# A change to a kernel

A Trainium2 kernel in raw Bass. Each change is traced through the code before it is run; then its result is given, and at the end why.

## The inputs

From the reference program:

~~~python
D_MODEL = 1024
BATCH = 1
SEQ = 256
DEPTH = 1
GRID_W = 64
CTX_LEN = 256
RMS_EPS = 1e-6
N_MOD = 6
NA_HEADS = 8
NA_HEAD_DIM = 64
NA_WIDTH = NA_HEADS * NA_HEAD_DIM
WIN_ROWS = 8
WIN_COLS = 16
NA_QCB = 16
NA_KCB = 32
HG_HEADS = 4
HG_DK = 128
HG_DV = 128
HG_KEY_WIDTH = HG_HEADS * HG_DK
HG_WIDTH = HG_HEADS * HG_DV
HG_CHUNK = 64
GQA_Q_HEADS = 8
GQA_KV_HEADS = 2
GQA_HEAD_DIM = 64
GQA_Q_WIDTH = GQA_Q_HEADS * GQA_HEAD_DIM
GQA_KV_WIDTH = GQA_KV_HEADS * GQA_HEAD_DIM
GQA_BLOCK = 128
ROPE_THETA = 10000.0
N_BRANCHES = 3
BRANCH_W = 512
N_GROUPS = 4
EXPERTS_PER_GROUP = 4
N_EXPERTS = N_GROUPS * EXPERTS_PER_GROUP
TOP_K = 2
EXPERT_HIDDEN = 512
IN_SPLITS = (NA_WIDTH, NA_WIDTH, NA_WIDTH,
             HG_KEY_WIDTH, HG_KEY_WIDTH, HG_KEY_WIDTH, HG_WIDTH, HG_WIDTH,
             GQA_Q_WIDTH, GQA_KV_WIDTH, GQA_KV_WIDTH,
             D_MODEL, D_MODEL, D_MODEL)
kernel_name = 'hybrid_na_hgrn2_gqa_hmoe_dit'
_drawn_inputs = setup_inputs
def setup_inputs(seed: int = 0) -> dict:
    key = jax.random.key(seed)
    ks = iter(jax.random.split(key, 32))
    d = D_MODEL
    def nrm(shape, s):
        return jax.random.normal(next(ks), shape, jnp.float32) * s
    return {
        'x': nrm((BATCH, SEQ, d), 1.0),
        'c': nrm((BATCH, d), 1.0),
        'ctx': nrm((BATCH, CTX_LEN, d), 1.0),
        'c_ctx': nrm((d,), 1.0),
        'w_ada': nrm((DEPTH, d, N_MOD * d), 0.5 * d ** -0.5),
        'b_ada': nrm((DEPTH, N_MOD * d), 0.02),
        'g_mix': 1.0 + nrm((DEPTH, d), 0.1),
        'g_ffn': 1.0 + nrm((DEPTH, d), 0.1),
        'w_in': nrm((DEPTH, d, IN_COLS), d ** -0.5),
        'na_rpb': nrm((DEPTH, NA_HEADS, 2 * WIN_ROWS - 1, 2 * WIN_COLS - 1), 0.1),
        'hg_lb_logits': nrm((DEPTH, 2, HG_KEY_WIDTH), 1.0),
        'hg_norm_g': 1.0 + nrm((DEPTH, HG_DV), 0.1),
        'gqa_qnorm_g': 1.0 + nrm((DEPTH, GQA_HEAD_DIM), 0.1),
        'gqa_knorm_g': 1.0 + nrm((DEPTH, GQA_HEAD_DIM), 0.1),
        'w_branch': nrm((DEPTH, N_BRANCHES, BRANCH_W, d), BRANCH_W ** -0.5),
        'w_out': nrm((DEPTH, d, d), d ** -0.5),
        'w_group_router': nrm((DEPTH, d, N_GROUPS), d ** -0.5),
        'b_group_router': nrm((DEPTH, N_GROUPS), 0.01),
        'w_expert_router': nrm((DEPTH, d, N_EXPERTS), d ** -0.5),
        'b_expert_router': nrm((DEPTH, N_EXPERTS), 0.01),
        'w_exp_gate': nrm((DEPTH, N_EXPERTS, d, EXPERT_HIDDEN), d ** -0.5),
        'w_exp_up': nrm((DEPTH, N_EXPERTS, d, EXPERT_HIDDEN), d ** -0.5),
        'w_exp_down': nrm((DEPTH, N_EXPERTS, EXPERT_HIDDEN, d), EXPERT_HIDDEN ** -0.5),
        'g_final': 1.0 + nrm((d,), 0.1),
    }
def setup_inputs(seed=0):
    import zlib
    import numpy as np
    out = dict(_drawn_inputs(seed))
    spreads = {}
    factors = {'b_ada': 3.642,
     'g_mix': 2.972,
     'na_rpb': 8.0,
     'hg_norm_g': 4.031,
     'gqa_qnorm_g': 8.0,
     'gqa_knorm_g': 8.0,
     'b_group_router': 53.874,
     'b_expert_router': 64.0,
     'g_ffn': 4.481}
    for name, (base, spread) in spreads.items():
        noise = np.random.default_rng([zlib.crc32(name.encode()), seed]).standard_normal(out[name].shape)
        drawn = base * np.exp(spread * noise) if base else spread * noise
        out[name] = jnp.asarray(drawn.astype(out[name].dtype))
    for name, factor in factors.items():
        out[name] = (out[name] * factor).astype(out[name].dtype)
    return out
~~~

## The kernel

This version passes the check below. Parts that the changes do not touch are left out, as marked.

~~~python
import numpy as np
import concourse.bass as bass
from concourse import mybir
from concourse.alu_op_type import AluOpType as ALU
from contextlib import ExitStack
F32 = mybir.dt.float32
I32 = mybir.dt.int32
I8 = mybir.dt.int8
U32 = mybir.dt.uint32
ACT = mybir.ActivationFunctionType
AX = mybir.AxisListType
P = 128
D = 1024
KD = D // P
L = 256
# ... lines 16 to 21 left out
HGH = 4
# ... lines 23 to 37 left out
FRONT = ["ff", "fb", "hq", "hg", "nq", "hi", "nk", "nv", "gq", "gkv"]
# ... lines 39 to 43 left out
RING_SLOTS = (3, 4, 5, 6, 7, 0, 9, 8, 1, 2)
LAP = 2 * len(RING_SLOTS) + 3
# ... lines 46 to 49 left out
SLOT_OF = [n % FSLOTS for n in range(len(FRONT))]
USES = [len([n for n in range(1, len(FRONT)) if SLOT_OF[n] == s]) for s in range(FSLOTS)]
MIXES = 4
# ... lines 53 to 66 stand in the diff
    if name in ("ff", "fb"):
        n = 4
    elif name[:2] in ("br",):
# ... lines 70 to 73 left out
FILLS = [f for g in FRONT if g[:3] != "out" for f in group_fills(g)]
# ... lines 75 to 79 left out
POOLED = (6, 7, 8, 9, 4, 5, 10, 11)
LOOP_SUMS = 6
PARTS = 4
PART_K = KD // PARTS
PARTS_BEHIND = {name: range(4 * i, 4 * i + 4) for i, name in enumerate(("hq", "hg", "nq", "hi", "nk", "nv"))}
PARTS_BEHIND["gq"], PARTS_BEHIND["gate0"] = range(24, 26), range(26, 32)
def fill_no(name, i=0):
    return [f[:2] for f in FILLS].index((name, i))
def multiplied(name):
    return max(n for n, f in enumerate(FILLS) if f[0] == name) + 1
def emptied(n):
    who = FILLS[n][2]
# ... lines 92 to 103 stand in the diff
SHARED += [(f"lev{v}", i) for v in range(LEVELS) for i in range(NT)] + [("s0", i) for i in range(2)]
SHARED += [("lev8", i) for i in range(2)] + [("o", i) for i in range(2)] + [("osq", i) for i in range(2)]
def ada_in_step(i):
    return [POOLED[i]] if 0 <= i < LOOP_SUMS else []
for _i in range(STEPS):
    SHARED += [("ada", g) for g in ada_in_step(_i)]
    if _i == GQA_TURN:
        SHARED += [("gqT", 0), ("gqT", 1), ("gkT", 0)]
    SHARED += [("pT", 2 * _i), ("pT", 2 * _i + 1)]
def shared_no(name, i=0):
    return SHARED.index((name, i))
def build(nc, d):
    ctx = ExitStack()
    with ctx:
        TOTAL = 56470
        sb = ctx.enter_context(nc.sbuf_tensor("sb", [P, TOTAL], F32))
        banks = [ctx.enter_context(nc.psum_tensor(f"bank{i}", [P, 512], F32)) for i in range(8)]
        proj = banks[0:3]
        part_bank = {2: banks[5], 6: banks[2], 7: banks[6], 5: banks[7]}
# ... lines 123 to 126 left out
        def at(start, *dims):
            n = int(np.prod(dims))
            v = sb[:, start:start + n]
            if len(dims) == 2:
                v = v.rearrange("p (a b) -> p a b", b=dims[1])
            if len(dims) == 3:
                v = v.rearrange("p (a b c) -> p a b c", b=dims[1], c=dims[2])
            return v
# ... lines 135 to 147 left out
        gkv = at(A0 + 11264, 4, 256)
        B0 = A0 + 3 * SLOT
        hT = at(B0, KD, 2 * L)
        F0 = B0 + 4096
        T_lat = at(F0, 8, L)
        forget = at(F0, 2, 8, L)
        ada_mix.append(at(F0, KD, 512))
# ... lines 155 to 160 stand in the diff
        gates = at(F0 + 2048, 3 * KD, L)
        o_sb, o_tmp = at(F0, 4, L), at(F0 + 1024, 4, L)
        b_rows = at(F0, 2, 512)
        C0 = F0 + 8192
# ... lines 165 to 170 left out
        AT = at(C0 + 4096, 4, 512)
# ... lines 172 to 188 left out
        gq = at(C0 + 10240, NT, 512)
# ... lines 190 to 225 left out
        sums = keep(32)
# ... lines 227 to 240 left out
        passes_f = keep(1)
        slot_weight = keep(LAST)
# ... lines 243 to 248 stand in the diff
        ada_sum = {g: at(F0 + 4096 + 512 * i, 512) for i, g in enumerate(ROW_GROUPS)}
        ada_sum.update({10: at(C0, 512), 11: at(C0 + 512, 512)})
# ... lines 251 to 253 left out
        places = [[p[:, 512 * b:512 * b + 512] for b in range(4)]
                  for p in places + [spare.rearrange("p t d -> p (t d)"), tables_half]]
        places.append([q[:, 512 * b:512 * b + 512] for q in (at(C0 + 4096, SLOT // 4), quarter) for b in range(2)])
# ... lines 257 to 264 left out
        def sem(name):
            return ctx.enter_context(nc.semaphore(name))
# ... lines 267 to 274 left out
        place_in = [sem(f"place_in{i}") for i in range(LAP)]
        pass_in = [sem(f"pass_in{m}") for m in range(3)]
        ada_in, ada_part_used, ada_summed = [sem("ada_in0"), sem("ada_in1")], sem("ada_part_used"), sem("ada_summed")
        fill_ready = sem("fill_ready")
        out_by = {"act": sem("fill_out_act"), "dve": sem("fill_out_dve"), "sums": sem("fill_out_sums")}
        shared_ready, shared_out = sem("shared_ready"), sem("shared_out")
        rms_ready, rms_root, c_ready = sem("rms_ready"), sem("rms_root"), sem("c_ready")
        h_ready = sem("h_ready")
        sums_ready = sem("operand_sums_ready")
        part_ready, part_copied = sem("part_products_ready"), sem("part_products_copied")
# ... lines 285 to 326 left out
        def wait_emptied(eng, n):
            who, count_ = emptied(n)
            eng.wait_ge(out_by[who], count_)
        def w_part(name, fh, kh):
            w = slot[SLOT_OF[FRONT.index(name)]].rearrange("p (k f) -> p k f", f=512)
            return w[:, 4 * kh:4 * kh + 4, 256 * fh:256 * fh + 256]
# ... lines 333 to 345 stand in the diff
            first, n = u % LAP, 512 * len(b)
            if first < 2 * len(RING_SLOTS):
                start = 2048 * (first % 2) + 512 * b[0]
                return slot[RING_SLOTS[first // 2]][:, start:start + n]
            if first == LAP - 3:
                return spare.rearrange("p t d -> p (t d)")[:, 512 * b[0]:512 * b[0] + n]
            if first == LAP - 2:
# ... lines 353 to 363 left out
        def _(sp):
            def load_blocks(u, b):
                n, kind, h, e = u // 12, u // 4 % 3, u // 2 % 2, u % 2
                row = d["expert_w"][6 * n + 3 * e + kind, :, 2048 * h + 512 * b[0]:2048 * h + 512 * (b[-1] + 1)]
                sp.dma_start(blocks_of(u, b), row).then_inc(place_in[u % LAP], 16)
            def load_unit(u):
                if in_parts(u):
                    load_blocks(u, (0, 1))
                    load_blocks(u, (2, 3))
                else:
                    load_blocks(u, (0, 1, 2, 3))
# ... lines 375 to 385 left out
            for i in range(4):
                sp.dma_start(hT[:, 2 * i:2 * i + 2, :], d["xcT"][:, 2 * i:2 * i + 2, :]).then_inc(x_in[i], 16)
# ... lines 388 to 394 left out
            for n, name in enumerate(FRONT):
                if name == "ff":
                    continue
                if earlier(n):
                    sp.wait_ge(fill_ready, multiplied(FRONT[earlier(n)[-1]]))
                if name == "gate5":
                    sp.wait_ge(pv_out, 2)
                    load_both(0)
# ... lines 403 to 410 stand in the diff
                    sp.wait_ge(gqa_ready, 1)
                    load_unit(LAP - 2)
                    sp.wait_ge(shared_out, shared_no("pT", 2 * STEPS - 1) + 1)
                    sp.wait_ge(pv_out, 4)
                    load_both(2)
                cols = SLOT // 2 if name == "gkv" else SLOT
                s = SLOT_OF[n]
                sp.dma_start(slot[s][:, 0:cols], d["front_w"][n, :, 0:cols]).then_inc(w_in_[s], 16)
                if name == "hq":
                    sp.wait_ge(ones_set, 1)
                    for q in range(2 * NT):
# ... lines 422 to 428 stand in the diff
                        sp.wait_ge(ada_part_used, q - 1)
                    sp.dma_start(ada_part[q % 2], d["ada_w"][q, :, :]).then_inc(ada_in[q % 2], 16)
                if name == "gate2":
# ... lines 432 to 438 stand in the diff
            load_both(5)
            load_both(6)
            sp.wait_ge(out_by["dve"], 12)
# ... lines 442 to 453 left out
            for u in range(LAP + 2, LOADS):
                if (u - LAP) % 2 == 0:
                    wait_half_used((u - LAP) // 2)
# ... lines 457 to 475 left out
        def _(pool):
            steps = [0]
            def link(ins):
                steps[0] += 1
                ins.then_inc(p_step, 1)
                pool.wait_ge(p_step, steps[0])
            pool.wait_ge(small_in, 16)
            for c_, s_, g in ((qcos, qsin, "gqn"), (kcos, ksin, "gkn")):
# ... lines 484 to 486 left out
                last = pool.tensor_tensor(s_, sm("sin"), gs, ALU.mult)
            last.then_inc(g_tab, 1)
# ... lines 489 to 491 left out
            pool.tensor_tensor(x_sums[2], x_part(1, 0), x_sums[1], ALU.subtract)
            pool.tensor_tensor(x_sums[3], x_part(1, 1), x_part(0, 1), ALU.subtract).then_inc(sums_ready, 1)
            def weight_sums(name):
                s = w_sums[name]
                g = FRONT.index(name)
                pool.wait_ge(w_in_[SLOT_OF[g]], 16 * len([m for m in earlier(g) + [g] if m]))
                if name == "nk":
# ... lines 499 to 511 stand in the diff
            pool.wait_ge(c_ready, 1)
            for q in range(PARTS * len(POOLED)):
                if q == 13:
                    weight_sums("hi")
                if q == 16:
                    last_weight_sum("hi")
                if q == 18:
                    weight_sums("nk")
                if q == 21:
                    last_weight_sum("nk")
                if q == 24:
# ... lines 523 to 528 stand in the diff
                    pool.wait_ge(xy_ready, LEVELS + 2)
                if q == 4 * PARTS:
                    pool.wait_ge(shared_out, shared_no("kc", 3) + 1)
                w = ada_part[q % 2].rearrange("p (k c) -> p k c", k=PART_K)
                if 5 <= q < 20:
                    for k in range(PART_K):
                        last = pool.tensor_scalar(w[:, k, :], w[:, k, :], cvec[:, k0 + k, 0:1], None, ALU.mult)
                else:
                    last = pool.tensor_tensor(w, w, cvec[:, k0:k0 + PART_K, 0:1].broadcast_to([P, PART_K, 512]), ALU.mult)
                link(last)
# ... lines 539 to 542 left out
                    ins = pool.tensor_tensor(ada_sum[g], ada_sum[g], w[:, 0, :], ALU.add)
                ins.then_inc(ada_part_used, 1)
# ... lines 545 to 550 stand in the diff
            rk = g_ms[:, 16:24].rearrange("p (a b) -> p a b", b=2).unsqueeze(3).broadcast_to([P, 4, 2, HD])
            q16 = gq.rearrange("p t (h c) -> p (t h) c", c=HD)
            k4 = gkv[:, :, 0:128].rearrange("p t (h c) -> p t h c", c=HD)
            link(pool.tensor_tensor(q16, q16, rq, ALU.mult))
            link(pool.tensor_tensor(k4, k4, rk, ALU.mult))
            for x, rot, c_, s_, nh in ((gq, g_rot, qcos, qsin, NH), (gkv, k_rot, kcos, ksin, 2)):
# ... lines 557 to 565 left out
                    link(pool.tensor_tensor(xh, xh, c_[:, t, :].unsqueeze(1).broadcast_to([P, nh, HD]), ALU.mult))
                    link(pool.tensor_tensor(x[:, t, 0:nh * HD], x[:, t, 0:nh * HD], rot[:, t, :], ALU.add))
# ... lines 568 to 573 stand in the diff
                pool.wait_ge(y_out, 2 * n + 2)
                pool.indirect_dma_start(d["y_rows"][:, :], bass.IndirectOffsetOnAxis(token_rows[:, n:n + 1], 0), y_sb, None,
# ... lines 576 to 590 left out
        def _(act):
            act.dma_start(cvec, d["cvec"]).then_inc(c_in, 16)
            act.dma_start(small[:, 0:SMALL_FIRST], d["small_w"][:, 0:SMALL_FIRST]).then_inc(first_in, 16)
            for k in range(0, KD, 2):
                act.wait_ge(x_in[k // 2], 16)
                act.activation(sq[:, k, :], hT[:, k, :], ACT.Square).then_inc(sq_by["act"], 1)
# ... lines 597 to 603 left out
            for g in range(MIXES):
                act.wait_ge(mix_ready, g + 1)
                if g > 1:
                    act.wait_ge(shared_ready, shared_no("mix", g - 2) + 1)
                act.activation(ada_rows[:, g % 2, :], score[g % 2][:, :], ACT.Copy).then_inc(mix_out, 1)
            act.wait_ge(for_root, 1)
            act.activation(lb_e, lb_e, ACT.Exp).then_inc(rooted, 1)
            def fill(n):
# ... lines 612 to 615 left out
                two = ps[:, :].rearrange("p (a b) -> p a b", a=2)
                done = out_by["act"]
                if name in ("ff", "fb"):
                    act.activation(forget[:, :, 4 * (name == "fb") + i, :], two, ACT.Sigmoid).then_inc(done, 1)
                elif name in ("hq", "hg"):
                    raw, sig = (QR, sig_q) if name == "hq" else (bT, sig_g)
                    act.activation(raw[:, 2 * i:2 * i + 2, :], two, ACT.Copy)
                    act.activation(sig[:, 2 * i:2 * i + 2, :], two, ACT.Sigmoid).then_inc(done, 1)
                elif name == "nq":
                    act.activation(na_q[:, 2 * i:2 * i + 2, :], two, ACT.Copy, scale=QSCALE).then_inc(done, 1)
                elif name == "gq":
# ... lines 627 to 637 stand in the diff
                dst = k_level.rearrange("p h l -> p (h l)").rearrange("p (b s m) -> p b s m", s=2, m=m)
                act.activation(dst, two_halves(A0 + 7168, 3 * HALF, m, HALF), ACT.Copy).then_inc(k_level_ready, 1)
            def copy_first(name):
# ... lines 641 to 648 stand in the diff
            for v in range(LEVELS):
                if 0 < v < LEVELS - 1:
                    level_keys(v + 1)
                if v < 2:
                    fill(fill_no("nq", v))
                if v == 3:
                    copy_first("hi")
# ... lines 656 to 658 left out
            act.wait_ge(shared_out, shared_no("o", 1) + 1)
            act.activation(o_tmp, o_sb, ACT.Square).then_inc(o_sq, 1)
            for i in range(2):
                act.wait_ge(shared_ready, shared_no("osq", i) + 1)
                act.activation(o_tmp[:, 2 * i:2 * i + 2, :],
                               shared[shared_no("osq", i) % 2][:, :].rearrange("p (a b) -> p a b", a=2),
                               ACT.Sqrt, bias=sm("eps"), scale=1.0 / P).then_inc(shared_out, 1)
            for i in range(STEPS):
                for e in range(2):
                    act.wait_ge(max_ready, 2 * i + e + 1)
                    if i:
                        act.wait_ge(shared_ready, shared_no("pT", 2 * i - 2 + e) + 1)
                    act.activation(probs[:, e, :], score[e][:, :], ACT.Exp, bias=nmax[:, 2 * i + e:2 * i + e + 1],
# ... lines 672 to 681 stand in the diff
            act.activation(stat[:, 4:5], sm("eps"), ACT.Sqrt)
            for t in range(NT):
# ... lines 684 to 702 left out
            act.activation(x_nat[:, 1, :], x_nat[:, 1, :], ACT.Copy, scale=x1_inv[:, 1:2]).then_inc(xn_ready, 1)
# ... lines 704 to 707 left out
            def pair(n):
                act.wait_ge(gate_ready, n + 1)
                act.wait_ge(he_ready, n)
                act.activation(sl, banks[2][:, :], ACT.Silu).then_inc(silu_ready, 1)
                act.wait_ge(turned, n + 1)
                act.wait_ge(down_ready, 2 * n)
                act.activation(heT, banks[6][:, :].rearrange("p (a b) -> p a b", b=P), ACT.Copy).then_inc(heT_ready, 1)
# ... lines 715 to 749 left out
        def _(pe):
            def take_slot(n):
                pe.wait_ge(w_in_[SLOT_OF[n]], 16 * len([m for m in earlier(n) + [n] if m]))
            def lhs(w, k, c, width=512):
                return w[:, k * width + c:k * width + c + P]
            def fill(n, ks=range(KD)):
                name, i, _ = FILLS[n]
                ps = banks[BANK_OF[n]]
                before = [m for m in range(n) if BANK_OF[m] == BANK_OF[n]]
                if before and ks[0] == 0:
# ... lines 760 to 765 stand in the diff
                    take_slot(g)
# ... lines 767 to 773 stand in the diff
                                            start=(k == 0), stop=(k == KD - 1))
                elif name == "gq":
                    for k in range(KD):
                        ins = pe.matmul(ps[:, :], hT[:, k, i * P:(i + 1) * P], w[:, k * 512:(k + 1) * 512],
                                        start=(k == 0), stop=(k == KD - 1))
                elif name == "gkv":
# ... lines 780 to 784 left out
                elif name[:2] == "br":
                    b = int(name[2])
                    src = (aT, bT, cT)[b]
# ... lines 788 to 791 left out
                elif name[:3] == "out":
                    for k in ks:
                        if name == "out0" and i == 0 and k % 2 == 0:
                            pe.wait_ge(out_by["dve"], 8 + k // 2 + 1)
                        ins = pe.matmul(ps[:, :], yT[:, k, i * P:(i + 1) * P], w[:, k * 512:(k + 1) * 512],
                                        start=(k == 0), stop=(k == KD - 1))
                if ks[-1] < KD - 1:
                    return
# ... lines 800 to 809 stand in the diff
                take_slot(FRONT.index(name))
                if name == "hi":
                    wait_emptied(pe, fill_no("nq", 0))
                    pe.wait_ge(mix_out, MIXES)
                if name == "nk":
                    pe.wait_ge(out_by["sums"], sums_no("hi", 4))
                if name == "nv":
                    wait_emptied(pe, fill_no("nk"))
                part_product(name, 1, w_part(name, 0, 0), x_part(0, 0))
            def fourth(name):
                pe.wait_ge(sums_ready, 1)
                if name == "hi":
                    wait_emptied(pe, fill_no("nq", 1))
                if name == "nk":
                    wait_emptied(pe, fill_no("hi"))
# ... lines 825 to 827 left out
            def sixth(name):
                pe.wait_ge(sums_ready, operand_no(name, 2))
                part_product(name, 6, w_sums[name][1], x_sums[1])
            def seventh(name):
                pe.wait_ge(sums_ready, operand_no(name, 3))
                part_product(name, 7, w_part(name, 1, 0), x_sums[3])
            def fifth(name):
                part_product(name, 5, w_sums[name][0], x_sums[0])
            def third(name):
# ... lines 837 to 842 stand in the diff
                return shared[n % 2]
            def level(v):
                pe.wait_ge(xy_ready, v + 1)
                pe.wait_ge(k_level_ready, v)
                for t in range(NT):
                    ps = take_shared(shared_no(f"lev{v}", t))
# ... lines 849 to 874 left out
            def ctx_state():
                pe.wait_ge(shared_out, shared_no("kc", 3) + 1)
                wait_emptied(pe, fill_no("hi"))
# ... lines 878 to 887 left out
            def outputs():
                pe.wait_ge(xy_ready, LEVELS + 2)
                pe.wait_ge(shared_out, shared_no("lev8", 1) + 1)
# ... lines 891 to 909 left out
            def turn_gqa_queries():
                pe.wait_ge(gqa_ready, 1)
                for i in range(2):
                    ps = take_shared(shared_no("gqT", i))
                    for r in range(2):
                        for t in range(NT):
                            src = gq[:, t, (2 * i + r) * P:(2 * i + r + 1) * P]
# ... lines 917 to 923 left out
            def ada_turn(g):
                pe.wait_ge(ada_summed, POOLED.index(g) + 1)
                ps = take_shared(shared_no("ada", g))
                src = ada_place(g)
# ... lines 928 to 949 left out
            def values(i):
                kind, t, c = UNITS[i]
                if i == 0:
                    wait_emptied(pe, fill_no("nv"))
                pe.wait_ge(shared_out, shared_no("pT", 2 * i + 1) + 1)
# ... lines 955 to 1051 left out
            wait_emptied(pe, fill_no("nq", 1))
            pe.wait_ge(out_by["sums"], sums_no("nv", 3))
            for i in range(STEPS):
                if i == 2 * 4:
                    pe.wait_ge(shared_out, shared_no("gkT") + 1)
# ... lines 1057 to 1060 left out
                    values(i - 1)
                if i == GQA_TURN:
# ... lines 1063 to 1068 stand in the diff
            pe.wait_ge(pv_out, 2)
            fill(fill_no("br0", 0))
            values(STEPS - 1)
            for b in range(3):
                if b == 1:
                    pe.wait_ge(b_ready, 1)
                elif b == 2:
# ... lines 1076 to 1084 left out
            def turn_tokens(t, h):
                pe.wait_ge(x1_ready, 2 * t + h + 1)
                if t == 0 and h == 0:
                    pe.wait_ge(shared_out, len(SHARED))
# ... lines 1089 to 1157 left out
            for i, g in enumerate(POOLED[LOOP_SUMS:]):
                pe.wait_ge(ada_summed, LOOP_SUMS + i + 1)
                pe.matmul(banks[4 + i][:, :], ones, ada_sum[g], start=True, stop=True).then_inc(row5_ready, 1)
# ... lines 1161 to 1202 left out
            def take_half(q):
                for u in (2 * q, 2 * q + 1):
                    pe.wait_ge(place_in[u % LAP], landed(u))
# ... lines 1206 to 1223 left out
            def gate(n, weights_at, q=None):
                pe.wait_ge(silu_ready, n)
                two_experts(banks[2], weights_at, KD, h_sb, q=q, n=n).then_inc(gate_ready, 1)
            def up(n, weights_at, q=None):
                pe.wait_ge(he_ready, n)
                two_experts(banks[3], weights_at, KD, h_sb, q=q).then_inc(up_ready, 1)
# ... lines 1230 to 1235 left out
            def down(n, i, weights_at, q=None):
# ... lines 1237 to 1239 left out
                two_experts(banks[4 + i], weights_at, KH, heT, q=q).then_inc(down_ready, 1)
# ... lines 1241 to 1288 left out
        def _(dve):
            steps = [0]
            def link(ins):
                steps[0] += 1
                ins.then_inc(v_step, 1)
                dve.wait_ge(v_step, steps[0])
# ... lines 1295 to 1299 left out
            for k in range(1, KD, 2):
                dve.wait_ge(x_in[k // 2], 16)
                dve.tensor_tensor(sq[:, k, :], hT[:, k, :], hT[:, k, :], ALU.mult).then_inc(sq_by["dve"], 1)
            dve.wait_ge(rms_root, 1)
            link(dve.reciprocal(rstd_row, rstd_row))
            def add_ada(g):
                n = shared_no("ada", g)
                ps = shared_wait(n)
                if g in ROW_GROUPS:
# ... lines 1309 to 1311 left out
                    dst = row2[:, 512 * r:512 * r + 512]
                    dve.tensor_tensor(dst, ps[:, :], b_rows[:, r, :], ALU.add).then_inc(shared_out, 1)
                else:
                    parts, dst = ps[:, :].rearrange("p (c q) -> p c q", c=4), mod[:, 4 * g:4 * g + 4, 0]
                    dve.tensor_reduce(dst, parts, AX.X, ALU.add).then_inc(shared_out, 1)
            b_ada = sm("b_ada")
            dve.wait_ge(first_in, 16)
            for g in range(MIXES):
# ... lines 1320 to 1322 left out
                parts = shared_wait(shared_no("mix", g))[:, :].rearrange("p (c q s) -> p c s q", c=4, q=4)[:, :, 0:2, :]
                dve.tensor_reduce(mod[:, ks, :], parts[:, 0:2], AX.X, ALU.add)
                link(dve.tensor_reduce(mod[:, KD + MIX_K * g:KD + MIX_K * g + MIX_K, :], parts[:, 2:4], AX.X, ALU.add))
                dve.sem_inc(shared_out, 1)
# ... lines 1327 to 1339 left out
            dve.tensor_tensor(lb_e, lg, lg, ALU.subtract).then_inc(for_root, 1)
# ... lines 1341 to 1345 left out
            for dr in range(2):
                name = ("ff", "fb")[dr]
                for h in range(HGH):
                    j = dr * 4 + h
                    dve.wait_ge(out_by["act"], emptied(fill_no(name, h))[1])
# ... lines 1351 to 1357 left out
                for h in range(HGH):
                    j = dr * 4 + h
                    dst = kcn[:, j, :]
# ... lines 1361 to 1372 left out
            dve.wait_ge(out_by["act"], emptied(fill_no("hq", 1))[1])
# ... lines 1374 to 1377 left out
            def shared_copy(n, dst):
                dve.tensor_copy(dst, shared_wait(n)[:, :]).then_inc(shared_out, 1)
# ... lines 1380 to 1382 left out
            dve.wait_ge(out_by["act"], emptied(fill_no("hg", 1))[1])
            dve.tensor_tensor(bT, bT, sig_g, ALU.mult).then_inc(silu_hg, 1)
            def products(v):
                for t in range(NT):
                    n = shared_no(f"lev{v}", t)
                    ps = shared_wait(n)[:, :].rearrange("p (h t) -> p h t", h=HGH)
                    dst = AT[:, t, :].rearrange("p (h t) -> p h t", h=HGH)
                    if v == 0:
                        m = ident.unsqueeze(1).broadcast_to([P, HGH, P])
                        dve.tensor_tensor(dst, ps, m, ALU.mult).then_inc(shared_out, 1)
                    else:
                        m = masks[:, v - 1, :].unsqueeze(1).broadcast_to([P, HGH, P])
                        dve.wait_ge(shared_out, n - 1)
                        dve.copy_predicated(dst, m, ps).then_inc(shared_out, 1)
            def join(v):
# ... lines 1398 to 1403 left out
                left = pairs[:, :, 0:1].broadcast_to([P, nb, m])
                right = pairs[:, :, 1:2].broadcast_to([P, nb, m])
# ... lines 1406 to 1414 left out
            T_of = [at(F0, 2048)]
            for v in range(1, LEVELS):
                size = 2048 >> v
# ... lines 1418 to 1444 stand in the diff
                products(v)
# ... lines 1446 to 1448 left out
                if v == 4:
                    sums_of_first("hi")
                    sums_of_seventh("hi")
# ... lines 1452 to 1471 left out
            def o_reciprocal(i):
                dve.wait_ge(shared_out, shared_no("osq", i) + 1)
                half = o_tmp[:, 2 * i:2 * i + 2, :]
                dve.reciprocal(half, half).then_inc(o_rec, 1)
# ... lines 1476 to 1484 left out
            def gqa_squares():
                wait_emptied(dve, fill_no("gkv", 1))
# ... lines 1487 to 1514 left out
            def values_out(k):
                dve.wait_ge(pv_ready, 4 * (k + 1))
                dst = (aT if k < 2 else cT)[:, :, (k % 2) * P:(k % 2 + 1) * P]
                dve.tensor_copy(dst, pv_bank[:, :].rearrange("p (c q) -> p c q", c=4)).then_inc(pv_out, 1)
            for i in range(STEPS):
                if i == G_STEP + 1:
                    gqa_norms()
                maxima(i)
# ... lines 1523 to 1528 stand in the diff
                    shared_copy(shared_no("gkT"), gkT)
                if i < 3:
                    (o_reciprocal_0, o_reciprocal_1, o_scaled)[i]()
                if i:
                    if i % 4 == 0:
                        values_out(i // 4 - 1)
# ... lines 1535 to 1540 stand in the diff
            dve.wait_ge(shared_out, shared_no("ada", POOLED[LOOP_SUMS - 1]) + 1)
            link(dve.tensor_tensor(mod[:, 24:40, 0], mod[:, 24:40, 0], b_ada[:, 24:40], ALU.add))
# ... lines 1543 to 1638 left out
            dve.tensor_tensor(r_d, e_best[:, :, 1], e_best[:, :, 0], ALU.subtract).then_inc(gexp_in, 1)
# ... lines 1640 to 1684 left out
            def gated(n):
# ... lines 1686 to 1688 left out
                dve.tensor_tensor(he, sl, banks[3][:, :], ALU.mult).then_inc(he_ready, 1)
            def turned_out(n):
                dve.wait_ge(turn_ready, n - (LAST - 1))
                dve.tensor_copy(ST_now, banks[7][:, 0:NT * P].rearrange("p (t c) -> p t c", t=NT)).then_inc(cutT_ready, 1)
# ... lines 1693 to 1695 left out
            def scattered(n, products=range(2 * NT)):
                for b in products:
# ... lines 1698 to 1700 left out
                    dve.tensor_tensor(y, y, banks[(0, 1, 7, 2)[b]][:, :], ALU.add).then_inc(scat_out, 1)
# ... lines 1702 to 1737 left out
            for i in range(2):
                dve.wait_ge(row5_ready, i + 1)
                part = row5[:, 512 * i:512 * i + 512]
                dve.tensor_tensor(part, part, banks[4 + i][:, :], ALU.add).then_inc(row5_out, 1)
# ... lines 1742 to 1824 left out
def level_masks():
    i = np.arange(P)
    out = np.zeros((P, LEVELS - 1, P), np.int8)
    for v in range(LEVELS - 1):
        m = 1 << v
        same = (i[:, None] // (2 * m)) == (i[None, :] // (2 * m))
        right = (i // m) % 2 == 1
# ... lines 1832 to 1839 left out
    for half in range(2):
# ... lines 1841 to 1851 left out
def kernel(**inputs):
# ... lines 1853 to 1866 left out
    gate = weight_slots(part["gate"])
# ... lines 1868 to 1923 left out
~~~

## The check

Each version is built for the chip and then run in the instruction-level simulator with its race detector on. The run must end, and the outputs must be finite and agree with the reference within bounds. A version can fail by a data race, a semaphore race, a deadlock, NaN or inf, wrong values, a read of memory that it has not written, or a refusal by the build. The simulator fills memory that was never written with NaN and refuses most reads of bytes that still belong to an earlier tile.

## Change 1, to the kernel above

~~~diff
--- before.py
+++ after.py
@@ -53,14 +53,15 @@
 MIX_K = KD // MIXES
 def earlier(n):
     return [m for m in range(n) if SLOT_OF[m] == SLOT_OF[n]]
-SEVEN = ("hi", "nk", "nv")
+GATES = tuple(f"gate{i}" for i in range(6))
+SEVEN = ("hi", "nk", "nv") + GATES
 PRODUCTS = 6
-def product_no(name, last):
-    return PRODUCTS * SEVEN.index(name) + last
+def product_no(name, m):
+    return PRODUCTS * SEVEN.index(name) + ((2, 4, 1, 6, 7, 5) if name in GATES else (1, 4, 2, 6, 7, 5)).index(m) + 1
 def sums_no(name, last):
     return 7 * SEVEN.index(name) + last
 def operand_no(name, last):
-    return 1 + 4 * SEVEN.index(name) + last
+    return 1 + (name in GATES) + 4 * SEVEN.index(name) + last
 def group_fills(name):
     if name in SEVEN:
         return [(name, 0, "sums")]
@@ -92,12 +93,14 @@
     return who, (7 if who == "sums" else 1) * sum(f[2] == who for f in FILLS[:n + 1])
 UNITS = [(k, t, c) for k in ("na", "gq") for t in range(NT) for c in range(4)]
 STEPS = len(UNITS)
-FILLER = [n for n in range(fill_no("gq"), fill_no("br0"))]
+FILLER = [n for n in range(fill_no("gq"), fill_no("gate0"))]
 FILLER_AT = {i: [] for i in range(STEPS)}
 for _i, _n in enumerate(FILLER):
-    FILLER_AT[_i * STEPS // len(FILLER)].append(_n)
+    FILLER_AT[_i].append(_n)
 G_STEP = [i for i in range(STEPS) if fill_no("gkv", 1) in FILLER_AT[i]][0]
-GATE_FILLS = fill_no("gate5", 1)
+GATE_FILLS = fill_no("gate5")
+def gate_at(i):
+    return GATES[(i - len(FILLER)) // 2], (i - len(FILLER)) % 2
 LEVELS = 8
 GQA_TURN = 2 * 4 - 1
 SHARED = [("mix", g) for g in range(MIXES)] + [("kc", i) for i in range(4)]
@@ -155,6 +158,7 @@
         sq = at(F0 + SLOT, KD, 512)
         F_ctx = at(F0 + 2048, 8, L)
         w_sums = {"hi": [at(A0 + 1024 * i, 4, L) for i in range(2)]}
+        x_half_sums = [at(F0 + 8192 + 2048 + 512 * i, 4, P) for i in range(4)]
         w_sums["nk"] = w_sums["nv"] = [at(F0 + 2048 + 1024 * i, 4, L) for i in range(2)]
         Kc = at(F0 + 4096, 8, L)
         kcn = at(F0 + 6144, 8, L)
@@ -243,6 +247,8 @@
         SW_now, ST_now = at(C0 + 6144, NT, P), at(C0 + 6144 + NT * P, NT, P)
         x1_inv = keep(2)
         spare = keep(NT * D, NT, D)
+        for g in GATES:
+            w_sums[g] = [spare[:, i, :].rearrange("p (k f) -> p k f", f=256) for i in range(2)]
         xT = [[at(C0 + 6144, 4, P), at(C0 + 6656, 4, P)],
               [at(C0 + 6144, 4, P), at(C0 + 5120, 4, P)]]
         ada_part = [spare[:, i, :] for i in range(2)]
@@ -333,13 +339,21 @@
         def x_part(kh, th):
             return hT[:, 4 * kh:4 * kh + 4, L * th:L * th + L]
         def out_part(name, fh, th):
+            if name in GATES:
+                c = 4 * GATES.index(name) + 2 * fh
+                return gates[:, c:c + 2, P * th:P * th + P]
             if name == "nk":
                 return na_k[:, 2 * fh:2 * fh + 2, L * th:L * th + L]
             return (v_hg if name == "hi" else na_v)[:, 2 * th:2 * th + 2, 256 * fh:256 * fh + 256]
-        def product_bank(name, m):
-            if m in part_bank:
-                return part_bank[m]
-            return banks[(m == 4) != (name != "hi")]
+        def x_half(kh, th):
+            return hT[:, 4 * kh:4 * kh + 4, P * th:P * th + P]
+        def product_out(name, m):
+            if name in GATES:
+                b, h = {1: (0, 0), 5: (0, 1), 3: (0, 0), 2: (1, 0), 4: (1, 1), 6: (2, 0), 7: (2, 1)}[m]
+                ps = banks[b][:, L * h:L * h + L]
+            else:
+                ps = (part_bank[m] if m in part_bank else banks[(m == 4) != (name != "hi")])[:, :]
+            return ps.rearrange("p (a b) -> p a b", a=2)
         def ada_place(g):
             return ada_sum[g]
         def blocks_of(u, b):
@@ -403,8 +417,6 @@
                     load_both(1)
                     sp.wait_ge(shared_out, shared_no("ada", POOLED[LOOP_SUMS - 1]) + 1)
                     load_unit(8)
-                    sp.wait_ge(ada_summed, len(POOLED))
-                    load_unit(LAP - 3)
                 if name == "out0":
                     load_both(3)
                     sp.wait_ge(routes_ready, 1)
@@ -422,7 +434,7 @@
                         sp.dma_start(d["y_rows"][q * P:q * P + P, :].rearrange("p (a b) -> p a b", b=256),
                                      zeros.unsqueeze(1).broadcast_to([P, 4, 256])).then_inc(rows_cleared, 16)
                 if name == "gkv":
-                    sp.wait_ge(part_ready, product_no("nv", 6))
+                    sp.wait_ge(part_ready, product_no("nv", 5))
                     sp.dma_start(na_bias, d["na_bias"]).then_inc(bias_in, 16)
                 for q in PARTS_BEHIND.get(name, ()):
                     if q > 1:
@@ -432,7 +444,9 @@
                     sp.wait_ge(b_ready, 1)
                     sp.dma_start(b_rows, d["b_rows"][:, 0:2, :]).then_inc(brow_in, 16)
                     sp.dma_start(row5.rearrange("p (a b) -> p a b", a=2), d["b_rows"][:, 2:4, :]).then_inc(row5_in, 16)
+                if name == "br2":
                     sp.dma_start(x_nat, d["x_nat"]).then_inc(xnat_in, 16)
+                    load_unit(LAP - 3)
             sp.wait_ge(out_by["dve"], 4)
             load_unit(9)
             sp.wait_ge(fill_ready, multiplied("br2"))
@@ -499,13 +513,15 @@
                     pool.wait_ge(kc_ready, 1)
                 if name == "nv":
                     pool.wait_ge(fill_ready, multiplied("nk"))
+                if name in GATES[1:]:
+                    pool.wait_ge(part_ready, product_no(SEVEN[SEVEN.index(name) - 1], 5))
                 pool.tensor_tensor(s[0], w_part(name, 1, 0), w_part(name, 1, 1), ALU.add).then_inc(sums_ready, 1)
                 pool.wait_ge(sums_ready, operand_no(name, 1))
                 pool.tensor_tensor(s[1], s[0], w_part(name, 0, 0), ALU.subtract).then_inc(sums_ready, 1)
                 pool.tensor_tensor(w_part(name, 1, 0), w_part(name, 0, 0), w_part(name, 1, 0), ALU.subtract)\
                     .then_inc(sums_ready, 1)
             def last_weight_sum(name):
-                pool.wait_ge(part_ready, product_no(name, 3))
+                pool.wait_ge(part_ready, product_no(name, 2))
                 pool.wait_ge(sums_ready, operand_no(name, 3))
                 pool.tensor_tensor(w_part(name, 0, 1), w_part(name, 0, 1), w_sums[name][1], ALU.subtract)\
                     .then_inc(sums_ready, 1)
@@ -523,6 +539,12 @@
                     weight_sums("nv")
                 if q == 26:
                     last_weight_sum("nv")
+                if q == 28:
+                    pool.wait_ge(shared_out, shared_no("o", 1) + 1)
+                    link(pool.tensor_tensor(x_half_sums[0], x_half(0, 1), x_half(0, 0), ALU.subtract))
+                    link(pool.tensor_tensor(x_half_sums[1], x_half(1, 1), x_half_sums[0], ALU.subtract))
+                    pool.tensor_tensor(x_half_sums[2], x_half(1, 0), x_half_sums[1], ALU.subtract)
+                    pool.tensor_tensor(x_half_sums[3], x_half(1, 1), x_half(0, 1), ALU.subtract).then_inc(sums_ready, 1)
                 g, k0 = POOLED[q // PARTS], q % PARTS * PART_K
                 pool.wait_ge(ada_in[q % 2], 16 * (q // 2 + 1))
                 if q == LOOP_SUMS * PARTS:
@@ -545,6 +567,8 @@
                 pool.wait_ge(ada_part_used, q + 1)
                 if q % PARTS == PARTS - 1:
                     pool.sem_inc(ada_summed, 1)
+            weight_sums(GATES[0])
+            last_weight_sum(GATES[0])
             pool.wait_ge(g_tab, 1)
             pool.wait_ge(g_rec, 1)
             rq = g_ms[:, 0:16].unsqueeze(2).broadcast_to([P, 16, HD])
@@ -568,6 +592,9 @@
             kx = gkv[:, NT:4, 0:128].rearrange("p t (h c) -> p t h c", c=HD)
             gk = sm("gkn").unsqueeze(1).unsqueeze(1).broadcast_to([P, 2, 2, HD])
             pool.tensor_tensor(kx, kx, gk, ALU.mult).then_inc(gqa_ready, 1)
+            for name in GATES[1:]:
+                weight_sums(name)
+                last_weight_sum(name)
             pool.wait_ge(rows_cleared, 16 * 2 * NT)
             for n in range(LAST):
                 pool.wait_ge(token_rows_ready, 2 * n + 2)
@@ -627,11 +654,6 @@
                     act.activation(gq[:, i, :], ps[:, :], ACT.Copy).then_inc(done, 1)
                 elif name == "gkv":
                     act.activation(gkv[:, 2 * i:2 * i + 2, :], two, ACT.Copy).then_inc(done, 1)
-                elif name[:4] == "gate":
-                    c = 4 * int(name[4:]) + 2 * i
-                    if c == 0:
-                        act.wait_ge(shared_out, shared_no("s0", 1) + 1)
-                    act.activation(gates[:, c:c + 2, :], two, ACT.Copy).then_inc(done, 1)
             def level_keys(v):
                 m = 1 << (v - 1)
                 act.wait_ge(xy_ready, v + 1)
@@ -641,8 +663,7 @@
                 act.wait_ge(part_ready, product_no(name, 1))
                 if name == "nv":
                     act.wait_ge(silu_hg, 2)
-                act.activation(out_part(name, 0, 0), product_bank(name, 1)[:, :].rearrange("p (a b) -> p a b", a=2),
-                               ACT.Copy).then_inc(part_copied, 1)
+                act.activation(out_part(name, 0, 0), product_out(name, 1), ACT.Copy).then_inc(part_copied, 1)
             for n in range(fill_no("nq")):
                 fill(n)
             level_keys(1)
@@ -672,10 +693,12 @@
                                    accum_out=sums[:, 2 * i + e:2 * i + e + 1]).then_inc(exp_ready, 1)
                 for n in FILLER_AT[i]:
                     fill(n)
+                if i >= len(FILLER) and gate_at(i)[1] == 0:
+                    copy_first(gate_at(i)[0])
                 if i == G_STEP:
                     act.wait_ge(for_root, 2)
                     act.activation(g_ms, g_ms, ACT.Sqrt, bias=sm("eps"), scale=1.0 / HD).then_inc(rooted, 1)
-            act.wait_ge(out_by["act"], emptied(GATE_FILLS)[1])
+            act.wait_ge(out_by["sums"], emptied(GATE_FILLS)[1])
             for b in range(3):
                 act.activation(gates[:, b * KD:(b + 1) * KD, :], gates[:, b * KD:(b + 1) * KD, :],
                                ACT.Sigmoid).then_inc(sig_gates, 1)
@@ -760,6 +783,8 @@
                     wait_emptied(pe, before[-1])
                 if name == "gq":
                     wait_emptied(pe, fill_no("nv"))
+                if (name, i) == ("br0", 0):
+                    wait_emptied(pe, GATE_FILLS)
                 g = FRONT.index(name)
                 w = slot[SLOT_OF[g]]
                 if i == 0:
@@ -767,7 +792,7 @@
                 if name == "fb":
                     for k in range(KD):
                         ins = pe.matmul(ps[:, :], lhs(w, k, i * P), hT[:, k, :], start=(k == 0), stop=(k == KD - 1))
-                elif name in ("hq", "hg", "nq") or name[:4] == "gate":
+                elif name in ("hq", "hg", "nq"):
                     for c in range(2):
                         for k in range(KD):
                             ins = pe.matmul(ps[:, c * L:(c + 1) * L], lhs(w, k, (2 * i + c) * P), hT[:, k, 0:L],
@@ -800,10 +825,10 @@
                 ins.then_inc(fill_ready, 1)
             def part_product(name, m, w, x):
                 for c in range(2):
-                    o = product_bank(name, m)[:, c * L:(c + 1) * L]
+                    o = product_out(name, m)[:, c, :]
                     for k in range(4):
                         own = slice(c * P, (c + 1) * P)
-                        left, right = (w[:, k, own], x[:, k, :]) if name == "nk" else (x[:, k, own], w[:, k, :])
+                        left, right = (x[:, k, own], w[:, k, :]) if name in ("hi", "nv") else (w[:, k, own], x[:, k, :])
                         ins = pe.matmul(o, left, right, start=(k == 0), stop=(k == 3))
                 ins.then_inc(fill_ready if m == 3 else part_ready, 1)
             def first(name):
@@ -837,6 +862,27 @@
                 pe.wait_ge(sums_ready, operand_no(name, 4))
                 pe.wait_ge(part_copied, SEVEN.index(name) + 1)
                 part_product(name, 3, w_part(name, 0, 1), x_part(1, 1))
+            def gate_first_half(name):
+                g = GATES.index(name)
+                take_slot(FRONT.index(name))
+                if g == 0:
+                    wait_emptied(pe, fill_no("gkv", 1))
+                else:
+                    pe.wait_ge(out_by["sums"], sums_no(name, 0) - 3)
+                part_product(name, 2, w_part(name, 0, 1), x_half(1, 0))
+                pe.wait_ge(sums_ready, operand_no(name, 0))
+                part_product(name, 4, w_part(name, 1, 1), x_half_sums[2])
+                pe.wait_ge(out_by["sums"], sums_no(name, 0))
+                part_product(name, 1, w_part(name, 0, 0), x_half(0, 0))
+            def gate_second_half(name):
+                pe.wait_ge(sums_ready, operand_no(name, 2))
+                part_product(name, 6, w_sums[name][1], x_half_sums[1])
+                pe.wait_ge(sums_ready, operand_no(name, 3))
+                part_product(name, 7, w_part(name, 1, 0), x_half_sums[3])
+                pe.wait_ge(part_copied, SEVEN.index(name) + 1)
+                part_product(name, 5, w_sums[name][0], x_half_sums[0])
+                pe.wait_ge(sums_ready, operand_no(name, 4))
+                part_product(name, 3, w_part(name, 0, 1), x_half(1, 1))
             def take_shared(n):
                 if n >= 2:
                     pe.wait_ge(shared_out, n - 1)
@@ -1063,6 +1109,9 @@
                     turn_gqa_queries()
                 for n in FILLER_AT[i]:
                     fill(n)
+                if i >= len(FILLER):
+                    name, half = gate_at(i)
+                    (gate_first_half, gate_second_half)[half](name)
                 if i == GQA_TURN:
                     turn_gqa_keys()
                 turn_probs(i)
@@ -1418,27 +1467,26 @@
                 T_of.append(at(C0 if v % 2 else F0, size))
             T_of.append(at(C0, 2048 >> LEVELS))
             out_sums = out_by["sums"]
-            def add_product(name, step, m, at_product, dst, src):
+            def add_product(name, step, m, dst, src):
                 if m == 3:
                     dve.wait_ge(fill_ready, multiplied(name))
                 else:
-                    dve.wait_ge(part_ready, product_no(name, at_product))
+                    dve.wait_ge(part_ready, product_no(name, m))
                 if step > 1:
                     dve.wait_ge(out_sums, sums_no(name, step - 1))
-                ps = product_bank(name, m)[:, :].rearrange("p (a b) -> p a b", a=2)
-                dve.tensor_tensor(out_part(name, *dst), ps, out_part(name, *src), ALU.add).then_inc(out_sums, 1)
+                dve.tensor_tensor(out_part(name, *dst), product_out(name, m), out_part(name, *src), ALU.add).then_inc(out_sums, 1)
             def sums_of_first(name):
                 dve.wait_ge(part_copied, SEVEN.index(name) + 1)
-                add_product(name, 1, 6, 4, (0, 1), (0, 0))
-                add_product(name, 2, 2, 3, (0, 0), (0, 0))
+                add_product(name, 1, 6, (0, 1), (0, 0))
+                add_product(name, 2, 2, (0, 0), (0, 0))
             def sums_of_seventh(name):
-                add_product(name, 3, 7, 5, (1, 1), (0, 1))
-                add_product(name, 4, 4, 2, (1, 0), (1, 1))
+                add_product(name, 3, 7, (1, 1), (0, 1))
+                add_product(name, 4, 4, (1, 0), (1, 1))
             def sums_of_fifth(name):
-                add_product(name, 5, 5, 6, (1, 1), (1, 1))
-                add_product(name, 6, 5, 6, (0, 1), (0, 1))
+                add_product(name, 5, 5, (1, 1), (1, 1))
+                add_product(name, 6, 5, (0, 1), (0, 1))
             def sum_of_third(name):
-                add_product(name, 7, 3, 7, (0, 1), (0, 1))
+                add_product(name, 7, 3, (0, 1), (0, 1))
             dve.wait_ge(masks_in, 16)
             products(0)
             for v in range(1, LEVELS):
@@ -1523,6 +1571,9 @@
                 normalise(i)
                 for g in ada_in_step(i):
                     add_ada(g)
+                if i >= len(FILLER) and gate_at(i)[1] == 1:
+                    sums_of_first(gate_at(i)[0])
+                    sums_of_seventh(gate_at(i)[0])
                 if i == GQA_TURN:
                     for q in range(2):
                         shared_copy(shared_no("gqT", q), gqT[:, 2 * q:2 * q + 2, :].rearrange("p a b -> p (a b)"))
@@ -1535,6 +1586,9 @@
                     dve.wait_ge(pv_ready, i)
                 for e in range(2):
                     shared_copy(shared_no("pT", 2 * i + e), probsT[:, e, :])
+                if i >= len(FILLER) and gate_at(i)[1] == 1:
+                    sums_of_fifth(gate_at(i)[0])
+                    sum_of_third(gate_at(i)[0])
                 if i == G_STEP:
                     gqa_squares()
             values_out(3)
~~~

### Trace

1. The hunks in order.
 - `SEVEN` gains six gates, and `product_no` and `operand_no` change.
 - `FILLER` shrinks, and `gate_at` is added.
 - `x_half_sums` goes at C0+2048 (four times 512 columns). The gates' `w_sums` go in `spare`.
 - `product_out` puts gate products into halves of `banks[0..2]`.
 - SP: unit LAP-3 and `x_nat` move behind br2, and the `na_bias` wait is renumbered.
 - Pool: waits on `part_ready`, four half sums at q == 28, and weight sums for the gates.
 - ACT: gate fills go, `copy_first` comes, and the wait before the sigmoids moves to `out_by["sums"]`.
 - PE: `gate_first_half`, `gate_second_half`, and an extra wait at br0.
 - DVE: `add_product` waits for its own product, and gate sums are placed at odd steps.

2. Step count. `STEPS` = 2*2*4 = 16. The fills before gate0 are gq 0,1 and gkv 0,1, so `FILLER` has 4 if gq has NT = 2 fills. `gate_at(4)` = (gate0, 0), `gate_at(5)` = (gate0, 1), `gate_at(15)` = (gate5, 1). `G_STEP` is 3. All six gates fit.

3. Do the `sums_ready` numbers agree? The x sums give 1, and hi, nk and nv give 4 each, total 13. The half sums at q == 28 follow nv's last sum at q == 26, giving 14. `operand_no("gate0", 0)` = 1 + 1 + 12 = 14. gate0's own four are 15 to 18, and `operand_no("gate1", 0)` = 2 + 16 = 18. They agree.

4. `part_ready` gives six per name. For gate0 the base is 18: product 2 gives 19, 4 gives 20, 1 gives 21, 6 gives 22, 7 gives 23, 5 gives 24. PE issues 2, 4, 1, then 6, 7, 5. Product 3 increments `fill_ready`, one per gate, as the single entry from `group_fills` wants. For the older names the table (1,4,2,6,7,5) gives 6 as 4, 2 as 3, 7 as 5, 4 as 2 and 5 as 6, the same numbers as the removed `at_product` arguments. The last old sum had 7 but used `fill_ready` anyway.

5. Arithmetic. Pool forms s0 = w10 + w11, s1 = s0 - w00, w10 := w00 - w10, w01 := w01 - s1. The inputs are T0 = x01 - x00, T1 = x11 - T0, x10 - T1, and x11 - x01. Outputs: P1+P2; P1+P6; +P7; +P4 and +P5; P1+P6+P5+P3. This is a consistent seven-product scheme. The product of w01 with x(1,0) comes before the overwrite, since `last_weight_sum` waits for `product_no(name, 2)`.

6. Could the gates' sums in `spare` meet the ada parts? `weight_sums(GATES[0])` follows the q loop, whose last act is `pool.wait_ge(ada_part_used, q + 1)`. For gate1 on, `pool.wait_ge(part_ready, product_no(previous, 5))` covers PE's reads of both sums, since 6 precedes 5 and TensorE matmuls complete in program order. The refill of `spare` by `load_unit(LAP - 3)` follows br2's slot wait. The definition of `FSLOTS` and the tail of `FRONT` are left out. With three front slots, br2 (18) shares with gate5 (15), and `fill_ready` at gate5 closes it.

7. The half sums occupy C0+2048 to C0+4096 after "o",1 has been copied out. The other users of that range stand in left-out lines, so nothing is concluded. The gates' range F0+4096 on also held `ada_sum` rows. Their last loop turn is at step 5 or so, and gate2 writes from step 8, behind PE's order.

8. Deadlock? gate0's first half at step 4 needs Pool past q == 28, which needs only "o",1 and ada loads. gate0's weight sums need product 2 from step 4, with no wait back. Pool then waits `g_rec`, from DVE's `gqa_norms` at step 4. Step 7's `gqa_ready` comes before gate1's sums in Pool's order, and gate1's second half follows `turn_gqa_queries`. gate1's sums need gate0's product 5 of step 5. No cycle in the printed lines.

9. Bank 0 in a gate. Product 1 is in columns 0:256, 5 in 256:512, 3 in 0:256 again. Could PE write 5 while ACT copies 1? `pe.wait_ge(part_copied, SEVEN.index(name) + 1)` stands before 5, so no. Could PE write 3 while DVE reads 5? `sums_of_fifth` follows `shared_copy(shared_no("pT", 2 * i + e), ...)`, which waits for `turn_probs(i)`. That is behind product 3 on PE, so bank 0 is quiet. The next gate's product 1 waits `sums_no(name, 0)`, all seven.

10. Bank 1. Products 2 and 4 are both in step i's first half. DVE reads them at step i+1, after product 6's count. The next gate's product 2 waits `sums_no(name, 0) - 3`, four sums done, which covers 6, 2, 7 and 4. Closed.

11. Bank 2. Product 6 goes to `(2, 0)` and 7 to `(2, 1)`: columns 0:256 and 256:512 of one bank on all partitions. PE:
 - `part_product(name, 6, ...)`
 - `pe.wait_ge(sums_ready, operand_no(name, 3))`
 - `part_product(name, 7, ...)`
 
 DVE, in `sums_of_first`, waits `part_copied`, then `part_ready` at `product_no(name, 6)`, 22 for gate0, and reads `product_out(name, 6)`. The value 22 is reached when 6 completes, and 7 brings 23. Does anything hold product 7 until DVE has read? Its only wait is on Pool's third sum, which depends on no DVE sum of this gate. Does anything hold DVE until 7 is done?

12. DVE's place at step i = 7 (gate1): `maxima(7)`, `normalise(7)`, no ada as i ≥ 6, then `sums_of_first`. `turn_probs(7)` comes after the gate on PE and waits for the normalised probabilities, so DVE has no need of PE past product 7 by then. The wait that saved bank 0 in step 9 comes only after this read. The middle trips (steps 9, 11, 13) and the last (15) have the same shape. The two accesses are unordered for every gate without ada work, and PE goes straight from 6 to 7 where Pool's sums are ready.

13. Does the disjointness of columns help? The Trainium skill's page on PSUM says a TensorE write and a VectorE read of one bank and quadrant at the same time raise a collision even on disjoint columns, and that the guard must be by bank. For the older names the two products had `banks[2]` and `banks[6]`, whole and separate, so the same early wait was harmless there. The `start` flag of product 7 clears only bits, so product 6's values stay. The fault is the concurrent access, not the sums.

14. Remaining: the br0 fill waits `GATE_FILLS`, and the sigmoids wait for all sums, since `emptied` multiplies by seven. SBUF growth is nil. Operands are legal: Pool touches only SBUF.

15. Weighing: counts, arithmetic and slot reuse close, except for the left-out users of C0+2048. The open fault is DVE's read of product 6 in `banks[2]` beside PE's write of product 7 in the same bank. The forecast is a PSUM bank conflict reported as a race, first at one of the early gates. The doubt left is whether the two meet in time or the detector works by byte range.

Verdict before the run: it fails with a data race (chance of passing: 36 in 100).

### Result

The version failed with a data race.

~~~text
PsumBankConflict: PSUM bank conflict (core 0): DVE READ(bank2) and the earlier PE WRITE(bank2) both use PSUM bank 2, partitions 0-31, and nothing orders them: the earlier instruction is PE instruction #735 and engine DVE is only synchronized with PE instructions through #727.
Prior Instruction I-2114 :  PE Matmult out=[dt.float32@bank2_set+384:[[512, 128], [1, 128]]] in=[dt.float32@sb_set+40832:[[56470, 128], [1, 128]], dt.float32@sb_set+6016:[[56470, 128], [1, 128]]] start_tensor_calc=False stop_tensor_calc=True tile_size=(128, 128) tile_position=(0, 0)  update:S[part_products_ready]++1
Current Instruction I-4329 : DVE TensorTensor wait:S[part_products_ready]>=22 out=[dt.float32@sb_set+30848:[[56470, 128], [256, 2], [1, 128]]] in=[dt.float32@bank2_set:[[512, 128], [1, 256]], dt.float32@sb_set+30720:[[56470, 128], [256, 2], [1, 128]]] op=AluOpType.add  update:S[fill_out_sums]++1
~~~

## Trying a fix

Steps 11 and 12 found it: `part_ready` at 22 is gate0's product 6, so the TensorTensor reads `bank2` while Matmult I-2114, the closing matmul of product 7 (`bank2_set+384`, increment 23), is unordered. For gates the read of 6 must wait for 7.

~~~diff
--- before.py
+++ after.py
@@ -1472,5 +1472,5 @@
                     dve.wait_ge(fill_ready, multiplied(name))
                 else:
-                    dve.wait_ge(part_ready, product_no(name, m))
+                    dve.wait_ge(part_ready, product_no(name, 7 if m == 6 and name in GATES else m))
                 if step > 1:
                     dve.wait_ge(out_sums, sums_no(name, step - 1))
~~~

The count becomes 23 for gate0, behind both writes of `banks[2]`; the next gate's product 6 waits for all seven sums. Product 7 needs only Pool's third sum and earlier PE work, none of it behind this DVE read, so no cycle is seen. Banks 0 and 1 are already ordered, and the older names keep their waits. The doubt is another fault in left-out users of C0+2048 or of the moved loads. Chance of passing: 77 in 100.

The patched version passed the check.

The pass confirms the added order in the simulator; the patched version was not run on a chip. The patch cures the fault: every gate's read of product 6 follows both writes of `banks[2]`. It gives up the overlap of that read with product 7. Another place is PE before product 7, with a wait for `sums_no(name, 1)` on `out_by["sums"]`, which no run tested.

## Why change 1 failed

The deciding rule is on the Trainium skill's page on PSUM: software keeps two engines apart by bank and quadrant. Before the change each gate fill raised `fill_ready` once, after its last matmul, and one ACT copy took the whole bank, so no count stood between two writes. If the accesses overlap on a chip, that page gives `PSUM_COLLISION`, status 1004 and mostly wrong data for the reader, so harm is possible.

The trace in hindsight. The trace's forecast was right, and steps 11 and 13 hold. Step 6 calls `pool.wait_ge(ada_part_used, q + 1)` the last act of the loop, but `pool.sem_inc(ada_summed, 1)` follows it when q is 31; the order that step relies on still holds. Step 12 is too narrow: "unordered for every gate without ada work" leaves out gate0, whose sums run at step 5, where `ada_in_step(5)` is not empty, and gate0 is the gate reported.

The result settles one half of the doubt of step 15: the checker goes by bank and missing order, since it reported disjoint columns of one bank. It does not show whether the two accesses would meet in time on a chip. The patched version keeps the order of step 9 for `banks[0]` and the layouts of steps 6 and 7, and it passed. Where these rest on left-out lines, the pass shows no fault but does not print the reason.

To carry over. When a change packs two matmul results into halves of one PSUM bank, check that each read of the first result by another engine is ordered against the PE write of the second where they share a quadrant. Either the read waits until that write is complete, or the write waits until the read is done. The next write there must also wait for the readers.
